# A change to a kernel

A Trainium2 kernel in raw Bass. Each change is traced through the code before it is run; then its result is given, and at the end why.

## The inputs

From the reference program:

~~~python
D_MODEL = 1024
BATCH = 1
SEQ = 256
DEPTH = 2
D_FF = 2816
A_HEADS = 8
A_KV_HEADS = 2
A_HEAD_DIM = 64
WINDOW = 128
A_BLOCK = 128
B_HEADS = 4
B_KEY_DIM = 128
B_VAL_DIM = 128
B_CHUNK = 64
C_HEADS = 16
C_Q_RANK = 256
C_KV_RANK = 256
C_NOPE = 64
C_ROPE = 32
C_V = 64
C_QBLOCK = 128
ROPE_THETA = 10000.0
LN_EPS = 1e-5
RMS_EPS = 1e-6
DEEPNORM_ALPHA = (2 * DEPTH) ** 0.25
DEEPNORM_BETA = (8 * DEPTH) ** -0.25
N_EVEN = (DEPTH + 1) // 2
N_ODD = DEPTH // 2
N_SUB = 3
A_Q_W = A_HEADS * A_HEAD_DIM
A_KV_W = A_KV_HEADS * A_HEAD_DIM
B_K_W = B_HEADS * B_KEY_DIM
B_V_W = B_HEADS * B_VAL_DIM
HYB_SPLITS = (A_Q_W, A_KV_W, A_KV_W, B_K_W, B_K_W, B_K_W, B_V_W, B_V_W)
HYB_IN = sum(HYB_SPLITS)
HYB_OUT = A_Q_W + B_V_W
MLA_DOWN = C_Q_RANK + C_KV_RANK + C_ROPE
F32 = jnp.float32
kernel_name = 'hybrid_swa_hgrn2_mla_macaron_deepnorm_adaln'
_drawn_inputs = setup_inputs
def setup_inputs(seed: int = 0) -> dict:
    key = jax.random.key(seed)
    ks = jax.random.split(key, 24)
    nrm = lambda k, shape, s: jax.random.normal(k, shape, F32) * s
    d = D_MODEL
    return {
        'x': nrm(ks[0], (BATCH, SEQ, d), 1.0),
        'c': nrm(ks[1], (BATCH, d), 1.0),
        'positions': jnp.broadcast_to(jnp.arange(SEQ, dtype=jnp.int32), (BATCH, SEQ)),
        'ada_w': nrm(ks[2], (DEPTH, d, N_SUB * 3 * d), 0.1 * d ** -0.5),
        'ada_b': nrm(ks[3], (DEPTH, N_SUB * 3 * d), 0.01),
        'ln_g': 1.0 + nrm(ks[4], (DEPTH, N_SUB, d), 0.01),
        'ln_b': nrm(ks[5], (DEPTH, N_SUB, d), 0.01),
        'ffn_w_gate': nrm(ks[6], (DEPTH, 2, d, D_FF), d ** -0.5),
        'ffn_w_up': nrm(ks[7], (DEPTH, 2, d, D_FF), d ** -0.5),
        'ffn_w_down': nrm(ks[8], (DEPTH, 2, D_FF, d), DEEPNORM_BETA * D_FF ** -0.5),
        'hyb_w_in': nrm(ks[9], (N_EVEN, d, HYB_IN), d ** -0.5),
        'hyb_w_out': nrm(ks[10], (N_EVEN, HYB_OUT, d), DEEPNORM_BETA * HYB_OUT ** -0.5),
        'attn_sink': nrm(ks[11], (N_EVEN, A_HEADS), 0.5),
        'hgrn_lb_logits': nrm(ks[12], (DEPTH + 1, B_K_W), 0.1),
        'hgrn_norm_w': 1.0 + nrm(ks[13], (N_EVEN, B_HEADS, B_VAL_DIM), 0.01),
        'mla_w_down': nrm(ks[14], (N_ODD, d, MLA_DOWN), d ** -0.5),
        'mla_q_norm': 1.0 + nrm(ks[15], (N_ODD, C_Q_RANK), 0.01),
        'mla_kv_norm': 1.0 + nrm(ks[16], (N_ODD, C_KV_RANK), 0.01),
        'mla_w_uq': nrm(ks[17], (N_ODD, C_Q_RANK, C_HEADS * (C_NOPE + C_ROPE)), C_Q_RANK ** -0.5),
        'mla_w_ukv': nrm(ks[18], (N_ODD, C_KV_RANK, C_HEADS * (C_NOPE + C_V)), C_KV_RANK ** -0.5),
        'mla_w_out': nrm(ks[19], (N_ODD, C_HEADS * C_V, d), DEEPNORM_BETA * (C_HEADS * C_V) ** -0.5),
    }
def setup_inputs(seed=0):
    import zlib
    import numpy as np
    out = dict(_drawn_inputs(seed))
    spreads = {}
    factors = {'ada_b': 6.899,
     'attn_sink': 8.0,
     'hgrn_lb_logits': 8.0,
     'hgrn_norm_w': 8.0,
     'mla_q_norm': 8.0,
     'mla_kv_norm': 8.0}
    for name, (base, spread) in spreads.items():
        noise = np.random.default_rng([zlib.crc32(name.encode()), seed]).standard_normal(out[name].shape)
        drawn = base * np.exp(spread * noise) if base else spread * noise
        out[name] = jnp.asarray(drawn.astype(out[name].dtype))
    for name, factor in factors.items():
        out[name] = (out[name] * factor).astype(out[name].dtype)
    return out
~~~

## The kernel

This version passes the check below. Parts that the changes do not touch are left out, as marked.

~~~python
import math
from contextlib import ExitStack
import numpy as np
import concourse.bass as bass
from concourse import mybir
F32 = mybir.dt.float32
F32R = mybir.dt.float32r
I32 = mybir.dt.int32
ALU = mybir.AluOpType
ACT = mybir.ActivationFunctionType
AX = mybir.AxisListType
P = 128
D = 1024
SEQ = 256
DFF = 2816
KD = D // P
NT = SEQ // P
CW = 256
NCH = DFF // CW
# ... lines 20 to 31 left out
def build(nc, A, out):
    subs = [("ffn", 0, 0), ("hyb", 0, 0), ("ffn", 0, 1), ("ffn", 1, 0), ("mla", 1, 0), ("ffn", 1, 1)]
    last_sub = len(subs) - 1
    n_slots = {"ffn": 3 * NCH, "hyb": 17, "mla": 15}
    base = [0]
# ... lines 37 to 39 left out
    ffn_units = [2 * NCH * sum(k == "ffn" for k, _, _ in subs[:s]) for s in range(len(subs) + 1)]
    with ExitStack() as ctx:
# ... lines 42 to 49 left out
        hT_hi = sb("hT_hi", [P, KD, SEQ], F32R)
        hT_lo = sb("hT_lo", [P, KD, SEQ], F32R)
        gate_row = sb("gate_row", [P, 3, D])
        fT_hi = sb("fT_hi", [P, NT, CW], F32R)
        fT_lo = sb("fT_lo", [P, NT, CW], F32R)
        arena = sb("arena", [P, 11264])
        ident = sb("ident", [P, P])
# ... lines 57 to 60 left out
        mod_G = sb("mod_G", [P, 6, KD])
        mod_B = sb("mod_B", [P, 6, KD])
# ... lines 63 to 69 left out
        scratch = arena[:, 3072:4096]
        acc_gate0 = arena[:, 10240:11264]
        acc = arena[:, 4096:7168]
        sg = arena[:, 7168:7680].rearrange("p (t n) -> p t n", t=NT)
        hid = arena[:, 7680:8192].rearrange("p (t n) -> p t n", t=NT)
# ... lines 75 to 126 left out
        banks = [ctx.enter_context(nc.psum_tensor(f"bank{i}", [P, 512], F32)) for i in range(8)]
        Y = [[banks[0], banks[1]], [banks[2], banks[3]]]
        G = [banks[4], banks[5]]
        T = [banks[6], banks[7]]
# ... lines 131 to 149 left out
        mods_ready = sem("mods_ready")
        gate_ready = sem("gate_ready")
        gu_done = sem("gu_done")
        silu_done = sem("silu_done")
        hid_ready = sem("hid_ready")
        hid_tr = sem("hid_tr")
        fT_hi_ready = sem("fT_hi_ready")
        fT_ready = sem("fT_ready")
# ... lines 158 to 162 left out
        n_tr = sem("n_tr")
        hf_act = sem("hf_act")
        hf_dve = sem("hf_dve")
        h_hi_ready = sem("h_hi_ready")
        h_ready = sem("h_ready")
# ... lines 168 to 231 left out
        for s, (kind, _, _) in enumerate(subs):
            if kind == "ffn":
                nxt = []
# ... lines 235 to 288 left out
        def mla_piece(stage, m):
            g, t = m
# ... lines 291 to 297 stand in the diff
        def slot_size(j):
            for s, (kind, _, _) in enumerate(subs):
                if kind == "mla" and base[s] <= j < base[s + 1]:
                    return mla_width(j - base[s])
# ... lines 302 to 313 left out
        FIRST = 2 * KD
        def first_piece(a):
            v, k = divmod(a, KD)
            return k, slice(v * D, (v + 1) * D), acc[:, v * D:(v + 1) * D] if v < 2 else acc_gate0
        def gate_base(s):
            return (2, 0)[s] if s < 2 else 2 * s
        class Count:
            def __init__(self, eng, s):
                self.eng, self.s, self.n = eng, s, 0
            def __call__(self, ins):
                ins.then_inc(self.s, 1)
# ... lines 325 to 330 stand in the diff
                with eng.Fori(0, 2) as i:
                    body(first, i, loop)
# ... lines 333 to 336 left out
        def _(sp):
            def load(j0, i, parts):
                if not (isinstance(i, int)) or j0 >= RAW:
# ... lines 340 to 365 left out
            sp.dma_start(cond[:, 0, :], A["c"][0].rearrange("(p k) -> p k", k=KD)).then_inc(cond_in, 16)
# ... lines 367 to 413 left out
            for t in range(NT):
                sp.wait_ge(x_ready, 2 * last_sub + t + 1)
# ... lines 416 to 418 left out
        def _(pool):
# ... lines 420 to 439 left out
            step(nc.gpsimd.memset(ident[:, :], 0.0))
            step.wait()
            nc.gpsimd.affine_select(out=ident[:, :], in_=ident[:, :], compare_op=ALU.not_equal, fill=1.0,
                                    base=0, pattern=[[-1, P]], channel_multiplier=1).then_inc(ident_ready, 1)
# ... lines 444 to 447 left out
                pool.dma_start(ln_nat[48 * v:48 * v + 48, :],
                               w.rearrange("l s (j p) -> (l s j) p", p=P)).then_inc(consts_in, 16)
# ... lines 450 to 456 stand in the diff
                pool.dma_start(ada_raw[:, a % ADA_RING, :], ada[0, :, k, cols]).then_inc(ada_full[a % ADA_RING], 16)
            def ln_tail(s):
                l, sub = divmod(s, N_SUB)
                if subs[s][0] == "hyb":
                    pool.wait_ge(ho_done, 8)
                elif subs[s][0] == "mla":
# ... lines 463 to 466 left out
                for t in range(NT):
# ... lines 468 to 471 left out
                    if s < last_sub:
                        pool.wait_ge(n_tr, 2 * (u + 3))
                    pool.wait_ge(ln_rows_in, 32 * (s + 1))
                    step(nc.gpsimd.tensor_tensor(x[:, t, :], x[:, t, :], ln_rows[:, 0, :], ALU.mult))
# ... lines 476 to 478 left out
            for s, (kind, _, _) in enumerate(subs):
                if kind == "ffn":
# ... lines 481 to 487 stand in the diff
                if kind == "hyb":
                    pool.wait_ge(y_ready, 2 * s)
# ... lines 490 to 493 left out
                    step(nc.gpsimd.affine_select(out=F, in_=F, compare_op=ALU.is_ge, fill=0.0, base=0,
                                                 pattern=[[1, P]], channel_multiplier=-1))
                    step(nc.gpsimd.affine_select(out=B, in_=B, compare_op=ALU.is_ge, fill=0.0, base=0,
# ... lines 497 to 600 left out
        def _(act):
            def split_hi(j0, i):
                if isinstance(i, int) and j0 >= ALL_SLOTS:
                    return
                act.wait_ge(raw_full[j0 % RAW], 32 * (j0 // RAW + 1 + RING // RAW * i))
                if j0 >= RING:
# ... lines 607 to 628 stand in the diff
                    act.wait_ge(o_att, m - 3)
                for a in range(2):
                    op = nc.scalar.activation(win_s[:, m % 2, a, :], win_s[:, m % 2, a, :], ACT.Exp,
                                              bias=neg_max[:, m % 2, a:a + 1], accum_out=den[:, m % 4, a:a + 1])
                op.then_inc(s_exp, 1)
            def gate_half(s, half, bank):
                w = 0.5 if subs[s][0] == "ffn" else 1.0
                act.wait_ge(ada_gate, gate_base(s) + 2 - half)
                nc.scalar.activation(gate_row[:, s % 3, half * 512:half * 512 + 512], bank[:, :], ACT.Copy,
                                     bias=w, scale=w).then_inc(gate_ready, 1)
            act.dma_start(x[:, 0, :], A["x"][0, 0:P, :]).then_inc(x_in[0], 16)
            act.wait_ge(cond_in, 16)
            nc.scalar.activation(cond[:, 1, :], cond[:, 0, :], ACT.Silu).then_inc(cond_ready, 1)
            act.wait_ge(acc_init, 1)
            act.dma_start(acc_gate0[0:1, :], A["ada_b"][0:1, 2 * D:3 * D]).then_inc(gate_bias, 16)
# ... lines 644 to 672 stand in the diff
                    ffn_walk(act, s, body)
# ... lines 674 to 680 stand in the diff
                        elif stage == "c":
                            t = m[1]
                            act.wait_ge(proj_done, P0 + t + 1)
                            nc.scalar.activation(c_tmp[:, t, :], banks[t][:, :], ACT.Square).then_inc(sq_ready, 1)
                        elif stage == "cT":
                            act.wait_ge(c_tr, m + 1)
                            for k in range(4):
                                op = nc.scalar.activation(c_tmp[:, m, k * P:(k + 1) * P], banks[6 + m][:, k * P:(k + 1) * P],
                                                          ACT.Copy, scale=norm_col[:, k:k + 1])
                            op.then_inc(c_mul, 1)
                            act.wait_ge(c_mul, m + 1)
                            nc.scalar.activation(hT_hi[:, 0:4, m * P:(m + 1) * P],
                                                 c_tmp[:, m, :].rearrange("p (k n) -> p k n", k=4), ACT.Copy)\
                                .then_inc(c_hi, 1)
                        elif stage == "uq":
# ... lines 696 to 699 left out
                            nc.scalar.activation(q_nat[:, t, :, :], banks[t][:, 0:384].rearrange("p (h n) -> p h n", h=4),
                                                 ACT.Copy, scale=MLA_SCALE).then_inc(proj_read, 1)
                        elif stage == "ukv":
# ... lines 703 to 706 left out
                            nc.scalar.activation(v_nat[:, g % 2, t, :].rearrange("p (h n) -> p h n", h=4), kv[:, :, 64:128],
                                                 ACT.Copy).then_inc(proj_read, 1)
                        elif stage == "S":
# ... lines 710 to 717 left out
                            for a in range(2):
                                op = nc.scalar.activation(mP[:, b, a, :], banks[2 + b][:, a * SEQ:(a + 1) * SEQ], ACT.Exp,
                                                          bias=neg_max[:, b, a:a + 1], accum_out=den[:, m % 4, a:a + 1])
                            op.then_inc(s_exp, 1)
                        elif stage == "V":
# ... lines 723 to 725 left out
                            for a in range(2):
                                h = 4 * g + 2 * p + a
                                op = nc.scalar.activation(m_o[:, t, h * 64:h * 64 + 64], banks[5][:, a * 64:a * 64 + 64],
                                                          ACT.Copy, scale=rden[:, m % 4, a:a + 1])
                            op.then_inc(o_att, 1)
                        elif stage == "owin":
                            for half in range(2):
                                bank = banks[(6, 7, 2, 3)[2 * m + half]]
                                act.wait_ge(o_tr, O0 + 2 * m + half + 1)
                                nc.scalar.activation(hT_hi[:, 4 * half:4 * half + 4, m * P:(m + 1) * P],
                                                     bank[:, :].rearrange("p (k n) -> p k n", k=4), ACT.Copy)\
                                    .then_inc(o_hi, 1)
                        for n in mla_split(stage, m):
                            split_hi(base[s] + n, 0)
# ... lines 740 to 748 stand in the diff
                            act.wait_ge(lb_pre, 1)
                            nc.scalar.activation(lb_logits, lb_logits, ACT.Exp).then_inc(lb_exp, 1)
                        elif stage == "proj":
                            g, t = m
                            act.wait_ge(proj_done, 2 * g + t + 1)
                            b = Y[0][t]
                            if g == 0:
                                kk = b[:, 0:128].rearrange("p (g n) -> p g n", g=2)
                                for c in range(2):
                                    nc.scalar.activation(k_dup[:, t, :, c * 64:c * 64 + 64], kk, ACT.Copy)
                                op = nc.scalar.activation(va[:, t, :], b[:, 128:256], ACT.Copy)
# ... lines 760 to 774 left out
                        elif stage == "qk":
                            act.wait_ge(lb_done, 1)
                            for n in range(2):
                                act.wait_ge(qk_tr, n + 1)
                                nc.scalar.activation(qT[:, 2 * n:2 * n + 2, :], G[n][:, :], ACT.Copy).then_inc(qk_act, 1)
                        elif stage == "S":
                            attention_exp(m)
                        elif stage == "P":
# ... lines 783 to 785 left out
                            nc.scalar.activation(win_pT[:, m % 2, :], banks[6][:, :], ACT.Copy).then_inc(pT_ready, 1)
# ... lines 787 to 826 left out
        def _(dve):
            step = Count(dve, dve_step)
            def split_lo(j0, i):
                if isinstance(i, int) and j0 >= ALL_SLOTS:
                    return
                dve.wait_ge(hi_ready, j0 + 1 + RING * i)
                n = slot_size(j0)
                nc.vector.tensor_tensor(w_lo[:, j0 % RING, 0:n], w_raw[:, j0 % RAW, 0:n],
                                        w_hi[:, j0 % RING, 0:n].bitcast(F32), ALU.subtract)\
                    .then_inc(lo_ready[j0 % RING], 1)
            def ada_piece(s, n0, i):
# ... lines 838 to 842 left out
                if a > 2:
                    dve.wait_ge(acc_step, a - 2 + 12 * i)
# ... lines 845 to 866 stand in the diff
                if s == 0:
                    nc.vector.scalar_tensor_tensor(out=mod_G[:, 0, :], in0=bank[:, 8:16], scalar=1.0,
                                                   in1=ln_col[:, 104:112], op0=ALU.add, op1=ALU.add)
                    nc.vector.tensor_tensor(mod_B[:, 0, :], bank[:, 0:8], ln_col[:, 96:104], ALU.add)\
                        .then_inc(mods_ready, 1)
                    return
                step(nc.vector.tensor_scalar(mod_1s[:, :], bank[:, 8:16], 1.0, None, ALU.add))
                step.wait()
                g, b = ln_col[:, (s - 1) * 8:s * 8], ln_col[:, 48 + (s - 1) * 8:48 + s * 8]
                nc.vector.tensor_tensor(mod_G[:, s, :], mod_1s[:, :], g, ALU.mult)
# ... lines 877 to 890 stand in the diff
                for half in range(2):
                    c = slice(half * 512, half * 512 + 512)
# ... lines 893 to 898 stand in the diff
                    step(nc.vector.bn_stats(stats[:, half, :], x[:, t, c]))
                step.wait()
                step(nc.vector.bn_aggr(mean_var[:, :], stats[:, :, :]))
                step.wait()
                nc.vector.tensor_scalar(var_eps[:, :], mean_var[:, 1:2], LN_EPS, None, ALU.add).then_inc(var_ready, 1)
                dve.wait_ge(rstd_ready, u + 1)
                nc.vector.tensor_scalar(x[:, t, :], x[:, t, :], mean_var[:, 0:1], rstd[:, 0:1],
                                        ALU.subtract, ALU.mult).then_inc(n_ready, 1)
            def hybrid(s):
# ... lines 908 to 915 stand in the diff
                        step.wait()
                        step(nc.vector.tensor_tensor(lb_tmp, lb_tmp, lb_logits[:, 2, :], ALU.max))
                        step.wait()
                        for v in range(3):
                            op = nc.vector.tensor_tensor(lb_logits[:, v, :], lb_logits[:, v, :], lb_tmp, ALU.subtract)
# ... lines 921 to 1018 left out
                    elif stage == "hnorm":
# ... lines 1020 to 1023 left out
                        nc.vector.tensor_scalar(ssq[:, 4 * m:4 * m + 4], ssq[:, 4 * m:4 * m + 4], 1.0 / P, RMS_EPS,
                                                ALU.mult, ALU.add).then_inc(ms_ready, 1)
                        dve.wait_ge(rms_ready, m + 1)
                        dve.wait_ge(gate_mul, m + 1)
                        for h in range(4):
                            c = slice(h * P, (h + 1) * P)
                            op = nc.vector.scalar_tensor_tensor(out=hq[:, m, c], in0=banks[2 + m][:, c],
                                                                scalar=rms[:, 4 * m + h:4 * m + h + 1],
                                                                in1=hg_gate[:, m, c], op0=ALU.mult, op1=ALU.mult)
                        op.then_inc(ho_ready, 1)
                        out_lo(2 + m, 4, banks[4 + m], m)
                    elif stage == "out" and m == (0, 1):
                        split_lo(base[s] + 19, 0)
            def mla(s):
# ... lines 1038 to 1044 stand in the diff
                                step(nc.vector.tensor_copy(turns[:, 0, t, 0:1], pos_col[:, t:t + 1]))
                            step.wait()
                            for t in range(NT):
                                for v in range(2):
                                    op = nc.vector.tensor_scalar(angle[:, v, t, :], freq[:, :], turns[:, 0, t, 0:1], None, ALU.mult)
                            step(op)
                            step.wait()
                            for v in range(2):
                                op = nc.vector.tensor_scalar(turns[:, v, :, :], angle[:, v, :, :], 0.5 / math.pi, (0.25, 0.0)[v],
                                                             ALU.mult, ALU.add)
# ... lines 1055 to 1087 left out
                    elif stage == "cT":
                        dve.wait_ge(c_hi, m + 1)
                        hi = hT_hi[:, 0:4, m * P:(m + 1) * P]
                        nc.vector.tensor_tensor(hT_lo[:, 0:4, m * P:(m + 1) * P],
                                                c_tmp[:, m, :].rearrange("p (k n) -> p k n", k=4), hi.bitcast(F32),
                                                ALU.subtract).then_inc(cT_ready, 1)
                    elif stage == "qkT":
                        for t in range(NT):
                            for n, dst in enumerate((mqT, mkT)):
                                bank = banks[(6, 7, 0, 1)[2 * t + n]]
# ... lines 1098 to 1122 left out
            def out_lo(n, k0, bank, t):
                dve.wait_ge(o_hi, n + 1)
                hi = hT_hi[:, k0:k0 + 4, t * P:(t + 1) * P]
                nc.vector.tensor_tensor(hT_lo[:, k0:k0 + 4, t * P:(t + 1) * P],
                                        bank[:, :].rearrange("p (k n) -> p k n", k=4), hi.bitcast(F32),
                                        ALU.subtract).then_inc(o_ready, 1)
            def first_step(a):
# ... lines 1130 to 1136 left out
                if k == 0 and a < FIRST:
                    nc.vector.tensor_scalar(part, ada_raw[:, a % ADA_RING, :], cond[:, 1, 0:1], None, ALU.mult)\
                        .then_inc(acc_step, 1)
                    return
                nc.vector.scalar_tensor_tensor(out=part, in0=ada_raw[:, a % ADA_RING, :], scalar=cond[:, 1, k:k + 1],
                                               in1=part, op0=ALU.mult, op1=ALU.add).then_inc(acc_step, 1)
# ... lines 1143 to 1146 left out
            dve.wait_ge(gate_bias, 16)
            dve.wait_ge(ln_col_tr, 1)
            nc.vector.tensor_copy(ln_col[:, :], G[1][:, 0:112]).then_inc(ln_col_ready, 1)
# ... lines 1150 to 1196 stand in the diff
            def ada_cols_of(s, bank):
                for v in range(2):
                    pe.wait_ge(acc_step, (s + 1) * PIECES if s > 0 else (v + 1) * KD)
                    for k in range(KD):
                        mm = nc.tensor.matmul(bank[:, v * KD + k:v * KD + k + 1],
# ... lines 1202 to 1204 left out
            def ada_gate_of(s, half, bank):
                part = (acc_gate0 if s == 0 else acc[:, 2 * D:3 * D])[:, half * 512:half * 512 + 512]
                mm = nc.tensor.matmul(bank[:, :], ones[:, :], part,
                                      start=True, stop=True)
                mm.then_inc(ada_gate, 1)
# ... lines 1210 to 1221 stand in the diff
                    mm.then_inc(before, 1)
                nc.tensor.matmul(dst, a_lo, b_hi, start=False, stop=False)
# ... lines 1224 to 1226 left out
            def out_project(s, n, t, slots, inputs):
                j0 = base[s] + slots + n
# ... lines 1229 to 1245 left out
            def mla(s):
                for stage, m in mla_plan():
                    if stage == "enter":
                        enter(s, m)
                    elif stage in M_SLOT:
                        g, t = m
                        piece = mla_piece(stage, m)
# ... lines 1253 to 1261 stand in the diff
                                pe.wait_ge(qk4_ready, 4 * g)
                            pe.wait_ge(proj_read, P0 + piece - (0 if g == 0 else 1))
                        elif stage == "ukv":
# ... lines 1265 to 1270 stand in the diff
                            w = slice(k % per * width, (k % per + 1) * width)
                            tok = slice(t * P, (t + 1) * P)
                            mm = product(bank[:, 0:width], hT_hi[:, k0 + k, tok], hT_lo[:, k0 + k, tok],
                                         w_hi[:, j0 % RING, w], w_lo[:, j0 % RING, w], k == 0, k == tiles - 1)
                            if t == 1 and k % per == per - 1 and k < tiles - 1:
# ... lines 1276 to 1280 left out
                    elif stage == "cT":
# ... lines 1282 to 1286 left out
                    elif stage == "qkT":
# ... lines 1288 to 1290 left out
                        for t in range(NT):
                            if t == 0 and m > 0:
                                pe.wait_ge(qk4_ready, 4 * m)
                            for n, src in enumerate((q_nat, k_nat)):
                                bank = banks[(6, 7, 0, 1)[2 * t + n]]
# ... lines 1296 to 1333 left out
                    elif stage == "owin":
                        pe.wait_ge(o_att, A0 + 16)
                        for half in range(2):
                            for k in range(4):
                                c = (4 * half + k) * P
                                mm = nc.tensor.transpose(banks[(6, 7, 2, 3)[2 * m + half]][:, k * P:(k + 1) * P],
                                                         m_o[:, m, c:c + P], ident[:, :])
# ... lines 1341 to 1343 left out
            def hybrid(s):
                for stage, m in hybrid_plan():
                    if stage == "enter":
                        enter(s, m)
# ... lines 1348 to 1359 stand in the diff
                            w = slice(k % per * width, (k % per + 1) * width)
                            tok = slice(t * P, (t + 1) * P)
                            mm = product(Y[0][t][:, 0:width], hT_hi[:, k, tok], hT_lo[:, k, tok],
                                         w_hi[:, j0 % RING, w], w_lo[:, j0 % RING, w], k == 0, k == KD - 1)
                            if t == 1 and k % per == per - 1 and k < KD - 1:
# ... lines 1365 to 1495 left out
            nc.tensor.transpose(G[1][:, 0:112], ln_nat[:, :], ident[0:112, 0:112]).then_inc(ln_col_tr, 1)
            pe.wait_ge(x_in[0], 16)
            enter(0, 0)
            ada_cols_of(0, T[1])
            pe.wait_ge(mods_ready, 1)
            pe.wait_ge(ln_col_ready, 1)
            pe.wait_ge(x_in[1], 16)
            enter(0, 1)
            for s, (kind, _, _) in enumerate(subs):
                if kind == "ffn":
                    plan = ada_plan[s]
                    def up(t, c0, i, ks):
# ... lines 1508 to 1518 stand in the diff
                            tok = slice(t * P, (t + 1) * P)
                            mm = product(G[t][:, :], hT_hi[:, k, tok], hT_lo[:, k, tok],
                                         w_hi[:, j0 % RING, w], w_lo[:, j0 % RING, w], k == 0, k == KD - 1)
                            if k == 3 and t == 1:
                                mm.then_inc(slot_used, 1)
                        if ks[-1] == KD - 1:
                            mm.then_inc(gu_done, 1)
                    def turn(t, c0, i, frees_slot=False):
                        pe.wait_ge(hid_ready, ffn_units[s] + 2 * c0 + 4 * i + t + 1)
                        for q in range(2):
                            mm = nc.tensor.transpose(T[t][:, q * P:(q + 1) * P], hid[:, t, q * P:(q + 1) * P],
                                                     ident[:, :])
                            if q == 0 and frees_slot:
                                mm.then_inc(slot_used, 1)
                        mm.then_inc(hid_tr, 1)
                    def down(t, c0, i, frees_slot=False):
                        j0 = base[s] + 3 * c0 + 2
                        pe.wait_ge(fT_ready, ffn_units[s] + 2 * c0 + 4 * i + t + 1)
                        if t == 0:
                            slot_wait(j0, i)
                        for half in range(2):
                            for q in range(2):
                                w = slice(q * D + half * 512, q * D + half * 512 + 512)
                                mm = product(Y[t][half][:, :], fT_hi[:, t, q * P:(q + 1) * P],
                                             fT_lo[:, t, q * P:(q + 1) * P], w_hi[:, j0 % RING, w],
                                             w_lo[:, j0 % RING, w], c0 == 0 and q == 0, c0 == NCH - 1 and q == 1,
                                             slot_used if frees_slot and half == 0 and q == 0 else None)
                        if c0 == NCH - 1:
                            mm.then_inc(y_ready, 1)
                            if t == 1:
                                pe.wait_ge(y_ready, 2 * s + 2)
                                pe.sem_inc(slot_used, 1)
                        elif t == 1:
                            mm.then_inc(slot_used, 1)
                    def body(c0, i, loop):
                        fin = None if loop is not None else fin_of(s, c0)
                        if fin is not None:
                            ada_cols_of(fin, T[1])
# ... lines 1557 to 1563 stand in the diff
                                ada_gate_of(fin, 0, T[0])
                                pe.wait_ge(mods_ready, fin + 1)
                            turn(1, c0, i)
                            if fin is not None:
                                pe.wait_ge(gate_ready, gate_base(fin) + 2)
                            if fin == 1:
                                ada_gate_of(0, 1, G[1])
                            up(0, c0 + 1, i, range(KD))
                            if fin == 1:
                                pe.wait_ge(gate_ready, 3)
                                ada_gate_of(0, 0, G[1])
# ... lines 1575 to 1577 left out
                        else:
                            up(1, c0, i, range(4))
                            down(0, c0, i)
                            if fin is not None:
                                ada_gate_of(fin, 0, T[0])
                                pe.wait_ge(mods_ready, fin + 1)
# ... lines 1584 to 1616 left out
~~~

## The check

Each version is built for the chip and then run in the instruction-level simulator with its race detector on. The run must end, and the outputs must be finite and agree with the reference within bounds. A version can fail by a data race, a semaphore race, a deadlock, NaN or inf, wrong values, a read of memory that it has not written, or a refusal by the build. The simulator fills memory that was never written with NaN and refuses most reads of bytes that still belong to an earlier tile.

## Change 1, to the kernel above

~~~diff
--- before.py
+++ after.py
@@ -291,7 +291,7 @@
             return {"c": 0, "kr": 2, "uq": 4 + 4 * g, "ukv": 6 + 4 * g}[stage] + t
         def mla_split(stage, m):
             g, t = m if isinstance(m, tuple) else (0, m)
-            return {("c", 0): [2], ("c", 1): [3, 4], ("kr", 1): [5], ("cT", 0): [6], ("cT", 1): [7], ("uq", 1): [8 + 2 * g],
+            return {("c", 0): [3], ("c", 1): [4], ("kr", 1): [5], ("cT", 0): [6], ("cT", 1): [7], ("uq", 1): [8 + 2 * g],
                     ("ukv", 1): [9 + 2 * g], ("owin", 0): [16]}.get((stage, t), [17] if (stage, m) == ("out", (0, 1)) else [])
         def mla_width(n):
             return 256 if n == 2 else (768, 1024)[(n + 1) % 2] if 3 <= n < MOUT else SLOT
@@ -325,6 +325,9 @@
                 self.n += 1
             def wait(self):
                 self.eng.wait_ge(self.s, self.n)
+        def turned(k):
+            n = k // 4 * 2 + k % 2
+            return slice(n * P, (n + 1) * P)
         def ffn_walk(eng, s, body):
             body(0, 0, None)
             for first, loop in ((1, 0), (6, 1)):
@@ -450,7 +453,7 @@
             pool.dma_start(ln_nat[96:112, :], A["ada_b"][0, 0:2 * D].rearrange("(j p) -> j p", p=P))\
                 .then_inc(consts_in, 16)
             pool.dma_start(x[:, 1, :], A["x"][0, P:2 * P, :]).then_inc(x_in[1], 16)
-            pool.wait_ge(h_ready, 2)
+            pool.wait_ge(h_ready, 4)
             for a in range(FIRST, PIECES):
                 pool.wait_ge(acc_step, a - ADA_RING + 1)
                 k, cols, _ = first_piece(a)
@@ -481,7 +484,7 @@
                     for loop, nxt in enumerate(ada_plan[s]):
                         acc_start(nxt)
                         if loop == 0:
-                            pool.wait_ge(h_ready, 2 * s + 2)
+                            pool.wait_ge(h_ready, 4 * s + 4)
                         with pool.Fori(0, 2) as i:
                             for n in range(12):
                                 ada_piece(nxt, n, i)
@@ -607,22 +610,26 @@
                     act.wait_ge(slot_used, j0 - RING + 1 + RING * i)
                 n = slot_size(j0)
                 nc.scalar.activation(w_hi[:, j0 % RING, 0:n], w_raw[:, j0 % RAW, 0:n], ACT.Copy).then_inc(hi_ready, 1)
-            def enter(s, tiles):
-                for t in tiles:
-                    u = 2 * s + t
-                    act.wait_ge(n_tr, 2 * u + 1)
-                    if t == 0:
-                        act.wait_ge(mods_ready, s + 1)
-                    if u > 0:
-                        act.wait_ge(h_ready, u)
-                    for k in range(4):
-                        mm = nc.scalar.activation(scratch[:, k * P:(k + 1) * P], G[t][:, k * P:(k + 1) * P],
-                                                  ACT.Identity, bias=mod_B[:, s, k:k + 1], scale=mod_G[:, s, k:k + 1])
+            def enter(s, t, between=None):
+                u = 2 * s + t
+                act.wait_ge(n_tr, 2 * u + 1)
+                if t == 0:
+                    act.wait_ge(mods_ready, s + 1)
+                if u > 0:
+                    act.wait_ge(h_ready, 2 * u)
+                for half in range(2):
+                    for k in (4 * half, 4 * half + 1):
+                        c = turned(k)
+                        mm = nc.scalar.activation(scratch[:, k * P:(k + 1) * P], G[t][:, c], ACT.Identity,
+                                                  bias=mod_B[:, s, k:k + 1], scale=mod_G[:, s, k:k + 1])
                     mm.then_inc(hf_act, 1)
-                    act.wait_ge(hf_act, u + 1)
-                    act.wait_ge(hf_dve, u + 1)
-                    nc.scalar.activation(hT_hi[:, :, t * P:(t + 1) * P],
-                                         scratch.rearrange("p (k n) -> p k n", k=KD), ACT.Copy).then_inc(h_hi_ready, 1)
+                    act.wait_ge(hf_act, 2 * u + half + 1)
+                    act.wait_ge(hf_dve, 2 * u + half + 1)
+                    nc.scalar.activation(hT_hi[:, 4 * half:4 * half + 4, t * P:(t + 1) * P],
+                                         scratch[:, half * 512:half * 512 + 512].rearrange("p (k n) -> p k n", k=4),
+                                         ACT.Copy).then_inc(h_hi_ready, 1)
+                    if half == 0 and between is not None:
+                        between()
             def attention_exp(m):
                 act.wait_ge(s_max, m + 1)
                 if m >= 4:
@@ -644,29 +651,38 @@
             split_hi(0, 0)
             for s, (kind, _, _) in enumerate(subs):
                 if kind == "ffn":
-                    for t in range(NT):
-                        enter(s, (t,))
-                        if s == 0:
-                            split_hi(t + 1, 0)
-                    if s > 0 and subs[s - 1][0] == "ffn":
-                        split_hi(base[s] + 2, 0)
+                    def silu(t, u):
+                        act.wait_ge(gu_done, u + 1)
+                        nc.scalar.activation(sg[:, t, :], G[t][:, 0:CW], ACT.Silu).then_inc(silu_done, 1)
+                    def take_hi(t, u):
+                        act.wait_ge(hid_tr, u + 1)
+                        nc.scalar.activation(fT_hi[:, t, :], T[t][:, 0:CW], ACT.Copy).then_inc(fT_hi_ready, 1)
+                    enter(s, 0)
+                    if s == 0:
+                        split_hi(1, 0)
+                        split_hi(2, 0)
+                    silu(0, ffn_units[s])
+                    enter(s, 1, lambda: take_hi(0, ffn_units[s]))
                     def body(c0, i, loop):
                         u = ffn_units[s] + 2 * c0 + 4 * i
                         nxt = base[s] + 3 * (c0 + 1)
                         fin = None if loop is not None else fin_of(s, c0)
                         for t in range(NT):
-                            act.wait_ge(gu_done, u + t + 1)
-                            nc.scalar.activation(sg[:, t, :], G[t][:, 0:CW], ACT.Silu).then_inc(silu_done, 1)
+                            ahead = t == 0 and c0 == 0
+                            if not ahead:
+                                silu(t, u + t)
                             if t == 1 and fin is not None:
                                 gate_half(fin, 0, T[0])
                             if t == 0 or c0 < NCH - 1:
                                 split_hi(nxt + 2 * t, i)
-                            act.wait_ge(hid_tr, u + t + 1)
-                            nc.scalar.activation(fT_hi[:, t, :], T[t][:, 0:CW], ACT.Copy).then_inc(fT_hi_ready, 1)
+                            if not ahead:
+                                take_hi(t, u + t)
                             if t == 0:
                                 if fin is not None:
                                     gate_half(fin, 1, G[0])
                                 split_hi(nxt + 1, i)
+                                if c0 == NCH - 1:
+                                    split_hi(nxt + 2, i)
                             elif fin == 1:
                                 gate_half(0, 1, G[1])
                                 gate_half(0, 0, G[1])
@@ -674,7 +690,7 @@
                 if kind == "mla":
                     for stage, m in mla_plan():
                         if stage == "enter":
-                            enter(s, (m,))
+                            enter(s, m)
                             if m == 1:
                                 act.wait_ge(angle_ready, 1)
                                 nc.scalar.activation(rot[:, :, :, :], angle[:, :, :, :], ACT.Sin).then_inc(rot_ready, 1)
@@ -740,9 +756,7 @@
                 if kind == "hyb":
                     for stage, m in hybrid_plan():
                         if stage == "enter":
-                            enter(s, (m,))
-                            if m == 1:
-                                split_hi(base[s] + 2, 0)
+                            enter(s, m)
                         elif stage == "lb":
                             act.wait_ge(diff_ready, 2)
                             nc.scalar.activation(dist[:, :, :], dist[:, :, :].bitcast(I32), ACT.Abs).then_inc(dist_abs, 1)
@@ -845,22 +859,26 @@
                 nc.vector.scalar_tensor_tensor(out=acc[:, v * D:(v + 1) * D], in0=ada_raw[:, a % ADA_RING, :],
                                                scalar=cond[:, 1, bass.ds(k + 4 * i, 1)], in1=acc[:, v * D:(v + 1) * D],
                                                op0=ALU.mult, op1=ALU.add).then_inc(acc_step, 1)
-            def enter(s, tiles):
-                for t in tiles:
-                    u = 2 * s + t
-                    dve.wait_ge(n_tr, 2 * u + 2)
-                    if u > 0:
-                        dve.wait_ge(h_ready, u)
-                    if t == 0:
-                        dve.wait_ge(mods_ready, s + 1)
-                    for k in range(4, 8):
-                        op = nc.vector.tensor_scalar(scratch[:, k * P:(k + 1) * P], T[t][:, (k - 4) * P:(k - 3) * P],
+            def enter(s, t, between=None):
+                u = 2 * s + t
+                dve.wait_ge(n_tr, 2 * u + 2)
+                if u > 0:
+                    dve.wait_ge(h_ready, 2 * u)
+                if t == 0:
+                    dve.wait_ge(mods_ready, s + 1)
+                for half in range(2):
+                    for k in (4 * half + 2, 4 * half + 3):
+                        op = nc.vector.tensor_scalar(scratch[:, k * P:(k + 1) * P], T[t][:, turned(k)],
                                                      mod_G[:, s, k:k + 1], mod_B[:, s, k:k + 1], ALU.mult, ALU.add)
                     op.then_inc(hf_dve, 1)
-                    dve.wait_ge(h_hi_ready, u + 1)
-                    nc.vector.tensor_tensor(hT_lo[:, :, t * P:(t + 1) * P],
-                                            scratch.rearrange("p (k n) -> p k n", k=KD),
-                                            hT_hi[:, :, t * P:(t + 1) * P].bitcast(F32), ALU.subtract)\
+                if between is not None:
+                    between()
+                for half in range(2):
+                    dve.wait_ge(h_hi_ready, 2 * u + half + 1)
+                    ks = slice(4 * half, 4 * half + 4)
+                    nc.vector.tensor_tensor(hT_lo[:, ks, t * P:(t + 1) * P],
+                                            scratch[:, half * 512:half * 512 + 512].rearrange("p (k n) -> p k n", k=4),
+                                            hT_hi[:, ks, t * P:(t + 1) * P].bitcast(F32), ALU.subtract)\
                         .then_inc(h_ready, 1)
             def mods(s, bank):
                 dve.wait_ge(ada_cols, s + 1)
@@ -877,14 +895,14 @@
                 step(nc.vector.tensor_tensor(mod_B[:, s, :], mod_1s[:, :], b, ALU.mult))
                 step.wait()
                 nc.vector.tensor_tensor(mod_B[:, s, :], mod_B[:, s, :], bank[:, 0:8], ALU.add).then_inc(mods_ready, 1)
-            def norm(s, t):
+            def residual(s, t):
                 u = 2 * s + t
                 dve.wait_ge(y_ready, u + 1)
                 if t == 0:
                     dve.wait_ge(gate_ready, max(gate_base(s) + 2, 4))
                 if s > 0:
                     dve.wait_ge(x_ready, 2 * (s - 1) + t + 1)
-                dve.wait_ge(h_ready, 2 * s + 2 + (t == 1 and s < last_sub))
+                dve.wait_ge(h_ready, 2 * (2 * s + 2 + (t == 1 and s < last_sub)))
                 for half in range(2):
                     c = slice(half * 512, half * 512 + 512)
                     step(nc.vector.tensor_tensor(scratch[:, c], Y[t][half][:, :], gate_row[:, s % 3, c], ALU.mult))
@@ -893,6 +911,8 @@
                     dve.wait_ge(dve_step, step.n - 1)
                     step(nc.vector.scalar_tensor_tensor(out=x[:, t, c], in0=x[:, t, c], scalar=ALPHA,
                                                         in1=scratch[:, c], op0=ALU.mult, op1=ALU.add))
+            def norm(s, t):
+                u = 2 * s + t
                 for half in range(2):
                     c = slice(half * 512, half * 512 + 512)
                     dve.wait_ge(dve_step, step.n - 1)
@@ -908,8 +928,7 @@
                 for stage, m in hybrid_plan():
                     if stage == "enter":
                         if m == 1:
-                            enter(s, (1,))
-                            split_lo(base[s] + 2, 0)
+                            enter(s, 1)
                     elif stage == "lb":
                         dve.wait_ge(mix_in, 80)
                         step(nc.vector.tensor_tensor(lb_tmp, lb_logits[:, 0, :], lb_logits[:, 1, :], ALU.max))
@@ -1038,7 +1057,7 @@
                 for stage, m in mla_plan():
                     if stage == "enter":
                         if m == 1:
-                            enter(s, (1,))
+                            enter(s, 1)
                             dve.wait_ge(mla_in, 48)
                             dve.wait_ge(freq_ready, 1)
                             for t in range(NT):
@@ -1150,47 +1169,61 @@
             dve.wait_ge(ln_col_ready, 1)
             mods(0, T[1])
             split_lo(0, 0)
-            enter(0, (0,))
+            enter(0, 0)
             split_lo(1, 0)
+            split_lo(2, 0)
             for s, (kind, _, _) in enumerate(subs):
                 if kind == "ffn":
-                    enter(s, (1,))
-                    if s == 0 or subs[s - 1][0] == "ffn":
-                        split_lo(base[s] + 2, 0)
                     plan = ada_plan[s]
+                    def hidden(t, u):
+                        dve.wait_ge(silu_done, u + 1)
+                        nc.vector.tensor_tensor(hid[:, t, :], sg[:, t, :], G[t][:, CW:2 * CW], ALU.mult)\
+                            .then_inc(hid_ready, 1)
+                    def take_lo(t, u):
+                        dve.wait_ge(fT_hi_ready, u + 1)
+                        nc.vector.tensor_tensor(fT_lo[:, t, :], T[t][:, 0:CW], fT_hi[:, t, :].bitcast(F32),
+                                                ALU.subtract).then_inc(fT_ready, 1)
+                    hidden(0, ffn_units[s])
+                    enter(s, 1, lambda: take_lo(0, ffn_units[s]))
                     def body(c0, i, loop):
                         u = ffn_units[s] + 2 * c0 + 4 * i
                         nxt = base[s] + 3 * (c0 + 1)
                         for t in range(NT):
-                            dve.wait_ge(silu_done, u + t + 1)
-                            nc.vector.tensor_tensor(hid[:, t, :], sg[:, t, :], G[t][:, CW:2 * CW], ALU.mult)\
-                                .then_inc(hid_ready, 1)
+                            ahead = t == 0 and c0 == 0
+                            if not ahead:
+                                hidden(t, u + t)
                             if loop is not None and loop < len(plan):
                                 for n in range((0, 2)[t], (2, 4)[t]):
                                     ada_piece(plan[loop], 6 * ((c0 - 1) % 5) + n, i)
                             if t == 0 or c0 < NCH - 1:
                                 split_lo(nxt + 2 * t, i)
-                            dve.wait_ge(fT_hi_ready, u + t + 1)
-                            nc.vector.tensor_tensor(fT_lo[:, t, :], T[t][:, 0:CW], fT_hi[:, t, :].bitcast(F32),
-                                                    ALU.subtract).then_inc(fT_ready, 1)
+                            if not ahead:
+                                take_lo(t, u + t)
                             if s == 0 and c0 == 0:
                                 for a in range(FIRST, FIRST + 2) if t == 0 else range(FIRST + 2, PIECES):
                                     first_step(a)
                             if t == 0:
                                 split_lo(nxt + 1, i)
+                                if c0 == NCH - 1:
+                                    split_lo(nxt + 2, i)
                                 if loop is None and fin_of(s, c0) is not None:
                                     mods(fin_of(s, c0), T[1])
+                                if c0 == NCH - 1:
+                                    residual(s, 0)
                             if loop is not None and loop < len(plan) and t == 1:
                                 for n in range(4, 6):
                                     ada_piece(plan[loop], 6 * ((c0 - 1) % 5) + n, i)
                     ffn_walk(dve, s, body)
                 if kind == "hyb":
                     hybrid(s)
+                    residual(s, 0)
                 if kind == "mla":
                     mla(s)
+                    residual(s, 0)
                 norm(s, 0)
                 if s < last_sub:
-                    enter(s + 1, (0,))
+                    enter(s + 1, 0)
+                residual(s, 1)
                 norm(s, 1)
         @block.tensor
         def _(pe):
@@ -1210,12 +1243,10 @@
             def enter(s, t):
                 if s > 0:
                     pe.wait_ge(n_ready, 2 * (s - 1) + t + 1)
-                for k in range(KD):
-                    bank = (G, T)[k // 4][t]
-                    mm = nc.tensor.transpose(bank[:, (k % 4) * P:(k % 4 + 1) * P], x[:, t, k * P:(k + 1) * P],
-                                             ident[:, :])
-                    if k % 4 == 3:
-                        mm.then_inc(n_tr, 1)
+                for bank, ks in ((G[t], (0, 1, 4, 5)), (T[t], (2, 3, 6, 7))):
+                    for k in ks:
+                        mm = nc.tensor.transpose(bank[:, turned(k)], x[:, t, k * P:(k + 1) * P], ident[:, :])
+                    mm.then_inc(n_tr, 1)
             def product(dst, a_hi, a_lo, b_hi, b_lo, start, stop, before=None):
                 mm = nc.tensor.matmul(dst, a_hi, b_hi, start=start, stop=False)
                 if before is not None:
@@ -1253,9 +1284,7 @@
                         width, tiles = {"c": (512, KD), "kr": (32, KD), "uq": (384, 2), "ukv": (512, 2)}[stage]
                         k0 = 2 if stage == "ukv" else 0
                         bank = banks[t + (2 if stage == "kr" else 0)]
-                        if stage == "c":
-                            pe.wait_ge(h_ready, 2 * s + t + 1)
-                        elif stage == "uq":
+                        if stage == "uq":
                             if g == 0:
                                 pe.wait_ge(cT_ready, t + 1)
                             else:
@@ -1265,6 +1294,8 @@
                             pe.wait_ge(proj_read, P0 + piece - 1)
                         per = min(tiles, SLOT // width)
                         for k in range(tiles):
+                            if stage == "c" and k % 4 == 0:
+                                pe.wait_ge(h_ready, 2 * (2 * s + t) + k // 4 + 1)
                             j0 = base[s] + M_SLOT[stage] + 2 * g + k // per
                             if t == 0 and k % per == 0:
                                 slot_wait(j0, 0)
@@ -1348,12 +1379,12 @@
                     elif stage == "proj":
                         g, t = m
                         width = HG[g][1]
-                        if g == 0:
-                            pe.wait_ge(h_ready, 2 * s + t + 1)
-                        else:
+                        if g > 0:
                             pe.wait_ge(proj_read, 2 * g + t - 1)
                         per = SLOT // width
                         for k in range(KD):
+                            if g == 0 and k % 4 == 0:
+                                pe.wait_ge(h_ready, 2 * (2 * s + t) + k // 4 + 1)
                             j0 = base[s] + HG_SLOT[g] + k // per
                             if t == 0 and k % per == 0:
                                 slot_wait(j0, 0)
@@ -1508,11 +1539,11 @@
                         u = ffn_units[s] + 2 * c0 + 4 * i + t
                         for k in ks:
                             j0 = base[s] + 3 * c0 + k // 4
-                            if k == 0:
-                                if c0 == 0 and isinstance(i, int):
-                                    pe.wait_ge(h_ready, 2 * s + t + 1)
-                                else:
-                                    pe.wait_ge(hid_ready, u - 1)
+                            if c0 == 0:
+                                if k % 4 == 0:
+                                    pe.wait_ge(h_ready, 2 * (2 * s + t) + k // 4 + 1)
+                            elif k == 0:
+                                pe.wait_ge(hid_ready, u - 1)
                             if k % 4 == 0 and t == 0:
                                 slot_wait(j0, i)
                             w = slice((k % 4) * 512, (k % 4 + 1) * 512)
@@ -1557,7 +1588,13 @@
                         turn(0, c0, i)
                         if fin is not None:
                             ada_gate_of(fin, 1, G[0])
-                        if c0 < NCH - 1:
+                        if c0 == 0:
+                            down(0, c0, i)
+                            up(1, c0, i, range(KD))
+                            turn(1, c0, i, frees_slot=True)
+                            up(0, c0 + 1, i, range(KD))
+                            down(1, c0, i)
+                        elif c0 < NCH - 1:
                             up(1, c0, i, range(KD))
                             down(0, c0, i, frees_slot=True)
                             if fin is not None:
~~~

### Trace

1. The diff, in order.
 - `mla_split`: slots 2 and 3 of the MLA list shift; slot 2 is dropped there.
 - `turned(k)`: new column map inside banks G[t] and T[t].
 - Pool: `h_ready` thresholds 2 become 4, and `2*s+2` become `4*s+4`.
 - ACT `enter`: two halves per tile, over `scratch`, `G[t]`, `hT_hi`, `hf_act`, `hf_dve`, `h_hi_ready`, with a `between` hook.
 - ACT FFN: `silu(0)` and `take_hi(0)` are hoisted, and `split_hi(nxt+2)` is added at c0=10. MLA and hybrid calls are adapted; the hybrid slot-2 split is removed.
 - DVE `enter`: halves, over `T[t]`, `scratch`, `hT_lo`, and two `h_ready` increments per tile.
 - DVE `norm` is split into `residual` and `norm`; `residual(s,0)` moves into chunk 10.
 - DVE FFN: `hidden(0)` and `take_lo(0)` are hoisted.
 - PE `enter`: transposes are regrouped, with `n_tr` per bank.
 - PE MLA, hybrid and `up`: `h_ready` is waited per four k.
 - PE body for c0=0: new order `down(0)`, `up(1)`, `turn(1)`, `up(0,1)`, `down(1)`.

2. Slot splits. With `RING*i` slots (3 per chunk) beside `4*i` units (2 per chunk), RING is 6. At c0=10, nxt is base of the next sub, and t=0 now splits nxt, nxt+1 and nxt+2. The removed users are hybrid `base[s]+2`, the FFN-after-FFN `base[s]+2`, and MLA entry 2 in ("c",0). MLA then has c0: [3], c1: [4]. Each slot is still split once, on both ACT and DVE. Sub 0 takes slots 1 and 2 before its first tile finishes. This closes.

3. Column map. `n = k // 4 * 2 + k % 2` gives k=0,1,4,5 → 0,1,2,3 in G[t] and k=2,3,6,7 → 0,1,2,3 in T[t]. ACT reads k=4·half and 4·half+1 from G[t]; DVE reads 4·half+2 and +3 from T[t]. All eight blocks are covered, and PE writes the same map. Values agree.

4. Semaphore counts, u=2s+t. `h_ready` gains 2 per tile: after tile 0 of sub 0 it is 2, after tile 1 it is 4, after sub s it is 4s+4. Pool's 4 and 4s+4 match. `residual(s,1)` waits 2(2s+3)=4s+6, which is the end of `enter(s+1,0)`; the scratch reuse is ordered. `hf_act` and `hf_dve` reach 2u+half+1 as waited. PE waits 2u+1 at k=0 and 2u+2 at k=4. The k=0..3 operands in `hT_hi` and `hT_lo` are complete at 2u+1. Counts close.

5. Does the hook deadlock at tile 1? ACT `enter(s,1)` does half 0, then `take_hi(0)` waits `hid_tr` from `turn(0)`. DVE finishes `hidden(0)` first, then both T[1] halves, then `take_lo(0)`. PE at c0=0 does `turn(0)`, `down(0)`, then `up(1)`; `down(0)` needs `fT_ready` only. Neither asks for tile 1's `h_ready`. For s=0, `enter(0,1)` is printed before the walk. The position of `enter(s,1)` for s>0 is left out. No printed wait closes a cycle.

6. Who still reads G[t] when PE's `up` begins to write it? PE waits `pe.wait_ge(h_ready, 2 * (2 * s + t) + k // 4 + 1)`, so for s=0, t=0, k=0 it needs 1. It then issues `product(G[t][:, :], ..., k == 0, ...)`, which overwrites all 512 columns of bank 4.

7. The increment that brings `h_ready` to 1 is DVE's first subtract. Its direct wait is `dve.wait_ge(h_hi_ready, 2 * u + half + 1)` = 1. ACT raises `h_hi_ready` to 1 with the half-0 Copy. Only after that does ACT issue half 1: k=4 and k=5, each reading `G[t][:, c]`, with c = columns 256:384 and 384:512 of bank 4. Those reads raise `hf_act` to 2, which feeds `h_hi_ready`=2 and then `h_ready`=2. PE has not waited for 2 at k=0.

8. Could something else order them? The transposes' `n_tr` comes before the reads, not after. DVE's own T[0] reads all precede its subtracts on one strict FIFO queue, so the T side is covered; the ACT side is not. `slot_wait` for slot 0 concerns `split_lo(0,0)`, issued before `enter(0,0)`. PE's printed `enter(0,1)` waits `mods_ready` and `x_in[1]`, and with s=0 skips `n_ready`. `up` waits for `hid_ready` only when c0 is not 0. None follows ACT's half-1 reads. The old version was safe because `h_ready` came after the single `h_hi_ready`, which followed every G read.

9. Do the two accesses plausibly overlap in time? By the Trainium skill's ScalarE page on activation tables, an ACTIVATE costs 186 ns + 0.833·N, plus about 93 ns per [128,1] pointer operand. With bias and scale both pointers and N=128 that is about 479 ns, and two with 93 ns of overlap take roughly 860 ns. The VectorE page's `(N+151)/0.96` for an fp32 `tensor_tensor` gives 691 ns at N=512. Both start from the half-0 Copy, so PE can be released while the k=5 read is running. The PSUM page says a TensorE write and a ScalarE read on one bank and quadrant at once raise `PSUM_COLLISION`. Either way, no semaphore orders the write after the read.

10. Tile 1 repeats it: `up(1,0)` waits `h_ready`=3 while ACT's half-1 reads of bank 5 come after `take_hi(0)`. DVE's `take_lo(0)` waits for `take_hi(0)`, not for those reads. This is also unordered. Hybrid `proj` and MLA `c` write Y[0] or banks 0 and 1, so their half waits do not touch G.

11. Chunk 10. `residual(s,0)` waits `y_ready` 2s+1, raised by `down(0,10)`, which follows `up(1,10,range(4))` and needs no `hidden(1)`. For s=0 gates 0 and 1 are made in the fin==1 turn of the `c0 < NCH - 1` branch, so `gate_ready` 4 is reachable. It reads Y[0], banks 0 and 1, while `down(1)` writes banks 2 and 3. No cycle appears.

12. Slot release at c0=0. The second `slot_used` moves from `down(0)` to the first transpose of `turn(1)`, after all of `up(1)`. MATMULs complete in program order, so slot 1 is free there; `down(1)` gives the third. Three per chunk remain, in order. `up(0,1)` waits `hid_ready` u−1 = 1, reached by `hidden(0)`, so G[0] is free. This closes.

13. Weighing. Counts, layout, slots and the reordered walk hold on the printed lines. The gap in steps 6 to 8 is met first, in the first FFN's first matmul: PE overwrites bank 4 on a half-tile signal while ACT still has columns 256:512 of it to read. It is unordered on every schedule, and the race detector should report it before wrong values are compared. The forecast is a data race on PSUM bank G[0].

Verdict before the run: it fails with a data race (chance of passing: 5 in 100).

### Result

The version failed with a data race.

~~~text
PsumBankConflict: PSUM bank conflict (core 0): PE WRITE(bank4) and the earlier Activation READ(bank4) both use PSUM bank 4, partitions 0-31, and nothing orders them: the earlier instruction is Activation instruction #9 and engine PE is only synchronized with Activation instructions through #7.
Prior Instruction I-1942 : ACT Activation out=[dt.float32@arena_set+3712:[[11264, 128], [1, 128]]] in=[dt.float32@bank4_set+384:[[512, 128], [1, 128]], dt.float32@mod_B_set+5:[[48, 128], [1, 1]], dt.float32@mod_G_set+5:[[48, 128], [1, 1]], 0] func=ActivationFunctionType.Identity  update:S[hf_act]++1
Current Instruction I-5625 :  PE Matmult wait:S[lo_ready0]>=1 out=[dt.float32@bank4_set:[[512, 128], [1, 512]]] in=[dt.float32r@w_hi_set:[[12288, 128], [1, 512]], dt.float32r@hT_hi_set:[[2048, 128], [1, 128]]] start_tensor_calc=True stop_tensor_calc=False tile_size=(128, 128) tile_position=(0, 0) 
~~~

## Trying a fix

Steps 6 to 8 found this fault: bank4 is `G[0]`, and Activation #9 is the k=5 read at column 384, raising `hf_act` to 2, while PE knows Activation only through #7. Step 10's bank 5 has the same gap; one `hf_act` wait in `up` closes both.

~~~diff
--- before.py
+++ after.py
@@ -1541,4 +1541,6 @@
                             j0 = base[s] + 3 * c0 + k // 4
                             if c0 == 0:
+                                if k == 0:
+                                    pe.wait_ge(hf_act, 2 * (2 * s + t) + 2)
                                 if k % 4 == 0:
                                     pe.wait_ge(h_ready, 2 * (2 * s + t) + k // 4 + 1)
~~~

`hf_act` reaches 2u+2 with the last read of `G[t]`, so PE overwrites neither bank early, and the half-tile waits on `h_ready` stay. ACT needs only `turn(0)` to pass `take_hi(0)`, which PE issues before `up(1)`, so no cycle appears. Later `hf_act` increments follow ACT's own wait on the counted ones. The remaining risk is a second fault in left-out lines, such as the place of `enter(s, 1)` for later sublayers; a pass is likelier than not. Chance of passing: 77 in 100.

The patched version passed the check.

The run confirms that one wait for `hf_act` 2u+2 before the first product lets both tiles pass; the patched version was not run on a chip. The patch cures the fault. It gives up only the overlap of PE's first products with ACT's second-half reads; the half-tile `h_ready` waits stay. Hybrid `proj` and MLA `c` write other banks and need no such wait. The forecast's risk about the place of `enter(s, 1)` rested on left-out lines.

## Why change 1 failed

The deciding rule, from the message, is that a PE write and an ACT read of one PSUM bank in the same 32-partition quadrant need an ordering. In the kernel before the change, one `h_hi_ready` per tile followed every G read, so `h_ready` freed the bank as well as the operands.

A chip would be exposed too: the Trainium skill's PSUM page says such overlap raises `PSUM_COLLISION`, and colliding readers mostly get wrong data. The overlap itself was not run on a chip; step 9's timings show only that it is possible.

The trace in hindsight. The forecast was right, and steps 6 to 8 decided it. Step 5 is false without changing the outcome where it says that `down(0)` needs `fT_ready` only: the printed `down` also calls `slot_wait(j0, i)` when `t == 0`. Step 4's 4s+6 for `residual(s,1)` holds only for `s < last_sub`; in the last sublayer the wait is 4s+4. Step 10's tile 1 race is a second instance on the printed lines; the failing run stopped before it, and the patched version orders it with the same wait. Step 5 left the place of PE's `enter(s,1)` for s>0 open, and step 11's gate count leans on `fin_of`, whose lines are left out; the patched version's run ended, which supports both as free of deadlock in the simulator.

To carry over. When a per-tile ready signal is split into halves so that a consumer can start early, check that each write of the consumer into a PSUM bank and quadrant that the later half still reads is ordered after those reads; data readiness of its inputs does not free its output bank.
